# A change to a kernel

A Trainium2 kernel in Tile for eight cores. Each change is traced through the code before it is run; then its result is given, and at the end why.

## The inputs

From the reference program:

~~~python
D_MODEL = 2048
BATCH = 1
SEQ = 128
DEPTH = 1
DEC_BATCH = 1
DEC_SEQ = 256
PAST_LEN = 128
GRID_W = 64
N_HEADS = D_MODEL // 256
HEAD_DIM = 128
ATT_W = N_HEADS * HEAD_DIM
MAX_KH = 8
KW = 16
QB = 16
KSPAN = QB + KW
N_QBLK = GRID_W // QB
Q_BLOCK = 128
FNET_GROUPS = 4
FNET_GDIM = D_MODEL // 16
FNET_W = FNET_GROUPS * FNET_GDIM
HY_W = D_MODEL // 4
HYENA_ORDER = 2
FILTER_EMB = 33
FILTER_FF = 64
MIN_DECAY = math.log(1e-2) / 1.5
MAX_DECAY = math.log(1e-2) / 0.3
W_MIX = ATT_W + FNET_W + HY_W
OFF_Q = 0
OFF_K = OFF_Q + ATT_W
OFF_V = OFF_K + ATT_W
OFF_GA = OFF_V + ATT_W
OFF_UB = OFF_GA + ATT_W
OFF_GB = OFF_UB + FNET_W
OFF_HC = OFF_GB + FNET_W
OFF_GC = OFF_HC + 3 * HY_W
OFF_MG = OFF_GC + HY_W
N_IN = OFF_MG + 3 * D_MODEL
EPS = 1e-6
NEG = -1e30
kernel_name = 'hybrid_natten_fnet_hyena_dit_step'
_drawn_inputs = setup_float32
def setup_float32(seed: int = 0) -> dict:
    key = jax.random.key(0)
    ks = jax.random.split(key, 24)
    nrm = jax.random.normal
    f32 = jnp.float32
    return {
        'x_prompt': nrm(ks[0], (BATCH, SEQ, D_MODEL), f32),
        'x_sample': nrm(ks[1], (DEC_BATCH, DEC_SEQ, D_MODEL), f32),
        'cache_k': nrm(ks[2], (DEC_BATCH, DEPTH, PAST_LEN, N_HEADS, HEAD_DIM), f32),
        'cache_v': nrm(ks[3], (DEC_BATCH, DEPTH, PAST_LEN, N_HEADS, HEAD_DIM), f32),
        'c': nrm(ks[4], (DEC_BATCH, D_MODEL), f32),
        'c_ctx': nrm(ks[5], (D_MODEL,), f32),
        'norm_g': 1.0 + 0.01 * nrm(ks[6], (DEPTH, D_MODEL), f32),
        'w_ada': nrm(ks[7], (DEPTH, D_MODEL, 3 * D_MODEL), f32) * D_MODEL ** -0.5,
        'b_ada': 0.02 * nrm(ks[8], (DEPTH, 3 * D_MODEL), f32),
        'w_in': nrm(ks[9], (DEPTH, D_MODEL, N_IN), f32) * D_MODEL ** -0.5,
        'q_norm_g': 1.0 + 0.01 * nrm(ks[10], (DEPTH, HEAD_DIM), f32),
        'k_norm_g': 1.0 + 0.01 * nrm(ks[11], (DEPTH, HEAD_DIM), f32),
        'rpb': 0.1 * nrm(ks[12], (DEPTH, N_HEADS, 2 * MAX_KH - 1, 2 * KW - 1), f32),
        'conv_w': nrm(ks[13], (DEPTH, 3, 3 * HY_W), f32) * 3 ** -0.5,
        'conv_b': 0.02 * nrm(ks[14], (DEPTH, 3 * HY_W), f32),
        'f_w1': nrm(ks[15], (DEPTH, FILTER_EMB, FILTER_FF), f32) * FILTER_EMB ** -0.5,
        'f_b1': 0.1 * nrm(ks[16], (DEPTH, FILTER_FF), f32),
        'f_freq': 1.0 + 0.01 * nrm(ks[17], (DEPTH, FILTER_FF), f32),
        'f_w2': nrm(ks[18], (DEPTH, FILTER_FF, FILTER_FF), f32) * FILTER_FF ** -0.5,
        'f_b2': 0.1 * nrm(ks[19], (DEPTH, FILTER_FF), f32),
        'f_w3': nrm(ks[20], (DEPTH, FILTER_FF, HYENA_ORDER * 2 * HY_W), f32) * FILTER_FF ** -0.5,
        'hy_bias': 0.5 * nrm(ks[21], (DEPTH, HYENA_ORDER, HY_W), f32),
        'w_br': nrm(ks[22], (DEPTH, W_MIX, D_MODEL), f32) * ATT_W ** -0.5,
        'w_out': nrm(ks[23], (DEPTH, D_MODEL, D_MODEL), f32) * D_MODEL ** -0.5,
    }
def setup_float32(seed=0):
    import zlib
    import numpy as np
    out = dict(_drawn_inputs(seed))
    spreads = {}
    factors = {'cache_k': 19.197,
     'norm_g': 6.245,
     'b_ada': 2.699,
     'q_norm_g': 64.0,
     'k_norm_g': 27.076,
     'rpb': 52.583,
     'conv_b': 8.0,
     'f_freq': 8.0,
     'cache_v': 8.0}
    for name, (base, spread) in spreads.items():
        noise = np.random.default_rng([zlib.crc32(name.encode()), seed]).standard_normal(out[name].shape)
        drawn = base * np.exp(spread * noise) if base else spread * noise
        out[name] = __import__('jax').numpy.asarray(drawn.astype(out[name].dtype))
    for name, factor in factors.items():
        out[name] = (out[name] * factor).astype(out[name].dtype)
    return out
def setup_inputs():
    return {k: jnp.asarray(v).astype(jnp.bfloat16) for k, v in setup_float32(0).items()}
~~~

## The kernel

This version passes the check below.

~~~python
import math
import numpy as np
import concourse.bass as bass
from concourse import mybir
BF = mybir.dt.bfloat16
F32 = mybir.dt.float32
AF = mybir.ActivationFunctionType
OP = mybir.AluOpType
AX = mybir.AxisListType
G8 = [list(range(8))]
C8 = ("core_a", "core_b", "hbm")
OFF_Q, OFF_K, OFF_V, OFF_GA = 0, 1024, 2048, 3072
OFF_UB, OFF_GB, OFF_HC, OFF_GC, OFF_MG = 4096, 4608, 5120, 6656, 7168
TOK = ((0, 128, 0), (1, 128, 128), (2, 128, 256))
def input_shard_spec():
    return {
        "cache_k": (None, None, None, C8, None),
        "cache_v": (None, None, None, C8, None),
        "rpb": (None, C8, None, None),
        "hy_bias": (None, None, C8),
        "norm_g": (None, C8),
        "w_br": (None, None, C8),
        "w_out": (None, None, C8),
    }
def _mask():
    col = np.arange(64)
    cs = np.clip(col - 8, 0, 48)
    ok = (col[None] >= cs[:, None]) & (col[None] < cs[:, None] + 16)
    return np.where(np.concatenate([ok, ok], 0), 0.0, -1e30)
def _constants():
    a = np.arange(256)
    wk = math.pi * (a + 0.5) / 256
    C = np.cos(np.outer(a, wk))
    S = np.sin(np.outer(a, wk))
    p = np.arange(128)
    wp = math.pi * (p + 0.5) / 128
    Cp = np.cos(np.outer(p, wp))
    Sp = np.sin(np.outer(p, wp))
    def tiles(m):
        return m.reshape(2, 128, 256).transpose(1, 0, 2).reshape(128, 512)
    FC = np.cos(2 * np.pi * np.outer(a, a) / 256)
    FS = -np.sin(2 * np.pi * np.outer(a, a) / 256)
    big = np.concatenate(
        [tiles(C), tiles(S), Cp, Sp, tiles(C.T), tiles(S.T), tiles(FC), tiles(FS), np.eye(128), np.kron(np.eye(2), np.eye(64)[::-1]), _mask()], 1
    )
    cd = np.cos(2 * np.pi * np.outer(p, p) / 128)
    sd = np.sin(2 * np.pi * np.outer(p, p) / 128)
    z = []
    for L in (128, 256):
        t = np.linspace(0.0, 1.0, L, dtype=np.float32)[:, None]
        w = np.float32(2.0 * math.pi / L) * np.arange(L, dtype=np.float32)[:, None]
        f = np.linspace(1e-4, 15, 16, dtype=np.float32)[None]
        z.append(np.concatenate([t, np.cos(w * f), -np.sin(w * f)], -1))
    zT = np.concatenate(z, 0).T.astype(np.float32)
    dl = np.abs(np.linspace(math.log(1e-2) / 1.5, math.log(1e-2) / 0.3, 512, dtype=np.float32))
    tp = np.linspace(0.0, 1.0, 128, dtype=np.float32)
    ts = np.linspace(0.0, 1.0, 256, dtype=np.float32)
    dec = np.exp(-np.concatenate([tp, ts])[:, None] * dl).astype(np.float32)
    return big, np.concatenate([cd, sd], 1), zT, dec
def kernel(tc, ins, outs):
    nc = tc.nc
    import ml_dtypes
    from contextlib import ExitStack
    big, cdsd, zT, dec = _constants()
    bfa = ml_dtypes.bfloat16
    big_d = nc.inline_tensor(np.ascontiguousarray(big.astype(bfa)), name="c_big")
    cd_d = nc.inline_tensor(np.ascontiguousarray(cdsd.astype(bfa)), name="c_cd")
    zT_d = nc.inline_tensor(np.ascontiguousarray(zT), name="c_z")
    dec_d = nc.inline_tensor(np.ascontiguousarray(dec), name="c_dec")
    w_in = ins["w_in"][0]
    w_ada = ins["w_ada"][0].rearrange("(k p) n -> p k n", p=128)
    wr = w_in.rearrange("(k p) n -> p k n", p=128)
    ET = mybir.EngineType
    V, A, P_, TE = nc.vector, nc.scalar, nc.gpsimd, nc.tensor
    es = ExitStack()
    with es:
        W = es.enter_context(tc.sbuf_pool(name="w", bufs=1))
        PS = es.enter_context(tc.psum_pool(name="ps", bufs=8))
        es.enter_context(tc.manual_schedule(engines={ET.PE, ET.DVE, ET.Activation, ET.Pool, ET.SP}))
        def T(shape, dt=BF, name=None, tag=None):
            return W.tile(shape, dt, name=name, tag=tag or name)
        def Q(shape, dt=F32, name=None):
            return PS.tile(shape, dt, tag="ps", name=name)
        cb = T([128, 3648], BF, "cb")
        ident = cb[:, 3328:3456]
        t1 = T([32, 128], BF, "t1")
        t2 = T([8, 128], BF, "t2")
        t3 = T([4, 192], BF, "t3")
        t4 = T([4, 64], BF, "t4")
        zt = T([33, 384], F32, "zt")
        fw1b = T([33, 64], BF, "fw1b")
        fw2b = T([64, 64], BF, "fw2b")
        fw3 = T([64, 4, 64], BF, "fw3")
        dc = T([128, 3, 64], F32, "dc")
        hyb = T([1, 2, 64], BF, "hyb")
        xt = T([128, 3, 2048], BF, "xt")
        xsrc = [ins["x_prompt"][0], ins["x_sample"][0, 0:128], ins["x_sample"][0, 128:256]]
        tone = T([1, 2], F32, "tone")
        V.memset(tone[:], 0.0)
        A.activation(tone[:, 1:2], tone[:, 0:1], AF.Tanh)
        V.memset(t4[:], 0.0)
        nc.scalar.dma_start(out=t1[0:16, :], in_=ins["c"][0].rearrange("(k p) -> k p", p=128))
        nc.scalar.dma_start(out=t1[16:32, :], in_=ins["c_ctx"].rearrange("(k p) -> k p", p=128))
        nc.scalar.dma_start(out=t2[0:2, :], in_=ins["norm_g"][0].rearrange("(k p) -> k p", p=128))
        nc.sync.dma_start(out=cb[:, 3328:3648], in_=big_d[:, 3328:3648])
        for t in range(3):
            nc.sync.dma_start(out=xt[:, t, :], in_=xsrc[t])
        ps = nc.sync.partition_id()
        nc.sync.dma_start(
            out=t2[2:8, :],
            in_=ins["b_ada"][0].rearrange("(t n) -> t n", t=3)[:, bass.ds(ps * 256, 256)].rearrange("t (k p) -> t k p", p=128),
        )
        wada = {}
        for i, nm in ((1, "sc"), (0, "sh")):
            tl = [T([128, 8, 256], BF, "wada_%s%d" % (nm, h)) for h in range(2)]
            wada[nm] = lambda k, c, tl=tl: tl[k // 8][:, k % 8, c]
            for h in range(2):
                nc.sync.dma_start(out=tl[h][:], in_=w_ada[:, 8 * h : 8 * h + 8, bass.ds(ps * 256 + i * 2048, 256)])
        def chunks(name, nch, width, src, tags=None, gate=None):
            kc = 16 // nch
            tl = [T([128, kc, width], BF, "%s_%d" % (name, i), tags[i] if tags else None) for i in range(nch)]
            if gate is not None:
                V.tensor_copy(out=tl[0][0:1, 0, 0:1], in_=gate)
            for i in range(nch):
                for c, n, s in src:
                    nc.sync.dma_start(out=tl[i][:, :, c : c + n], in_=s[:, i * kc : i * kc + kc])
            return lambda k, c: tl[k // kc][:, k % kc, c]
        def col(off, step, n):
            return wr[:, :, bass.ds(ps * step + off, n)]
        wMG = [None] * 3
        wMG[0] = chunks("wMG0", 4, 256, [(0, 256, col(OFF_MG, 256, 256))])
        pp = nc.gpsimd.partition_id()
        mhalf = T([128, 3], F32, "mhalf")
        P_.memset(mhalf[:], -0.5)
        P_.memset(mhalf[:, 2:3], -1.0)
        cw = ins["conv_w"][0].rearrange("j (g n) -> j g n", g=3)
        cbias = ins["conv_b"].rearrange("j (g n) -> j g n", g=3)
        nc.gpsimd.dma_start(out=zt[:], in_=zT_d[:, :])
        nc.gpsimd.dma_start(out=fw1b[:], in_=ins["f_w1"][0])
        for i, nm in ((0, "f_b1"), (1, "f_freq"), (2, "f_b2")):
            nc.gpsimd.dma_start(out=t4[i : i + 1, :], in_=ins[nm][:, :])
        mod = T([128, 8, 2, 4], F32, "mod")
        cc0_ = tc.collective(replica_groups=G8, shared_outs=[mod[:]], sems=1)
        cc0 = cc0_.__enter__()
        ss = T([128, 3, 2], F32, "ss")
        NA = 1792
        junka = T([128, NA], F32, "junka", "wbr")
        junkb = T([128, 2048 - NA], F32, "junkb")
        rx = T([128, 3], F32, "rx")
        xT = T([128, 16, 384], BF, "xT")
        xs = T([128, 3, 256], BF, "xs")
        XN = [None] * 3
        def sq_a(t):
            A.activation(junka[:], xt[:, t, 0:NA], AF.Square, scale=2048.0**-0.5, accum_out=ss[:, t, 0:1])
        def sq_b(t):
            V.scalar_tensor_tensor(junkb[:], xt[:, t, NA:2048], 1.0 / 2048, xt[:, t, NA:2048], OP.mult, OP.mult, accum_out=ss[:, t, 1:2])
        def x_rms(t):
            V.scalar_tensor_tensor(rx[:, t : t + 1], ss[:, t, 0:1], 1e-6, ss[:, t, 1:2], OP.add, OP.add)
            P_.tensor_tensor(rx[:, t : t + 1], rx[:, t : t + 1], mhalf[:, 0:1], OP.pow)
        def x_scale(t):
            XN[t] = T([128, 2048], BF, "XN%d" % t, "kvall" if t % 2 else "tg")
            V.tensor_scalar(XN[t][:], xt[:, t, :], rx[:, t : t + 1], None, OP.mult)
        pts = {}
        def x_trans(t):
            for g in range(4):
                pt = Q([128, 4, 128], BF, "pt")
                for i in range(4):
                    k = g * 4 + i
                    TE.transpose(pt[:, i, :], XN[t][:, k * 128 : k * 128 + 128], ident)
                pts[t, g] = pt
        def x_evac(t):
            for g in range(4):
                dst = xT[:, g * 4 : g * 4 + 4, t * 128 : t * 128 + 128]
                if g != 3:
                    V.tensor_copy(out=dst, in_=pts[t, g][:])
                else:
                    A.copy(dst, pts[t, g][:])
        vec = T([128, 32], F32, "vec")
        th0 = T([128, 32], F32, "th0")
        s2 = T([128, 32], F32, "s2")
        sT = T([128, 16, 4], BF, "sT")
        hi = sT[:, :, 0:2].rearrange("p k v -> p v k")
        lo = sT[:, :, 2:4].rearrange("p k v -> p v k")
        s2v = s2[:].rearrange("p (v k) -> p v k", v=2)
        fw1 = T([33, 64], F32, "fw1")
        fw2 = T([64, 64], F32, "fw2")
        tp1 = Q([128, 32], BF, "tp1")
        TE.transpose(tp1[:], t1[:], ident[0:32, 0:32])
        sq_a(0)
        sq_b(0)
        V.tensor_copy(out=vec[:], in_=tp1[:])
        x_rms(0)
        nc.gpsimd.dma_start(out=t3[0:3, :].rearrange("j (g n) -> j g n", g=3), in_=cw[:, :, bass.ds(pp * 64, 64)])
        nc.gpsimd.dma_start(out=t3[3:4, :].rearrange("j (g n) -> j g n", g=3), in_=cbias[:, :, bass.ds(pp * 64, 64)])
        sq_a(1)
        sq_b(1)
        x_scale(0)
        A.activation(th0[:], vec[:], AF.Tanh, scale=0.5)
        x_rms(1)
        nc.gpsimd.dma_start(out=fw2b[:], in_=ins["f_w2"][0])
        nc.gpsimd.dma_start(out=fw3[:], in_=ins["f_w3"][0].rearrange("k (a n) -> k a n", a=4)[:, :, bass.ds(pp * 64, 64)])
        x_trans(0)
        V.scalar_tensor_tensor(s2[:], th0[:], 1.0, vec[:], OP.add, OP.mult)
        V.tensor_copy(out=hi, in_=s2v)
        V.tensor_tensor(lo, s2v, hi, OP.subtract)
        sq_a(2)
        sq_b(2)
        x_scale(1)
        A.copy(fw1[:], fw1b[:])
        x_evac(0)
        x_rms(2)
        nc.gpsimd.dma_start(out=dc[:], in_=dec_d[:, :].rearrange("(t p) n -> p t n", p=128)[:, :, bass.ds(pp * 64, 64)])
        nc.gpsimd.dma_start(out=hyb[:], in_=ins["hy_bias"][:, :, :])
        x_trans(1)
        x_scale(2)
        zero8 = T([128, 8], BF, "zero8")
        V.memset(zero8[:], 0.0)
        def ada(nm, dst):
            TE.matmul(dst[:].rearrange("p j v -> p (j v)"), wada[nm](0, slice(0, 128)), zero8[:], start=True, stop=False)
            for h in range(2):
                for j in range(2):
                    for k in range(8 * h, 8 * h + 8):
                        TE.matmul(dst[:, j, :], wada[nm](k, slice(j * 128, j * 128 + 128)), sT[:, k, :], start=False, stop=(j == 1 and k == 15))
        tp4 = Q([64, 4], BF, "tp4")
        TE.transpose(tp4[:], t4[:], ident[0:4, 0:4])
        tp2 = Q([128, 8], BF, "tp2")
        TE.transpose(tp2[:], t2[:], ident[0:8, 0:8])
        p1 = Q([64, 384], F32, "p1")
        TE.matmul(p1[:], fw1[:], zt[:], start=True, stop=True)
        v4 = T([64, 4], F32, "v4")
        V.tensor_copy(out=v4[:], in_=tp4[:])
        frq = T([64, 1], F32, "frq")
        V.tensor_scalar(frq[:], v4[:, 1:2], 1.0 / (2 * math.pi), None, OP.mult)
        v2 = T([128, 8], F32, "v2")
        V.tensor_copy(out=v2[:], in_=tp2[:])
        bsc1 = T([128, 2], F32, "bsc1")
        V.tensor_scalar(bsc1[:], v2[:, 4:6], 1.0, None, OP.add)
        x_evac(1)
        x_trans(2)
        MAGIC = 12582912.0
        def sin_layer(psum, bcol, out):
            a = T([64, 384], F32, "sa")
            V.tensor_scalar(a[:], psum, v4[:, bcol : bcol + 1], frq[:], OP.add, OP.mult)
            r = T([64, 384], F32, "sr")
            V.tensor_scalar(r[:], a[:], MAGIC, MAGIC, OP.add, OP.subtract)
            V.tensor_tensor(a[:], a[:], r[:], OP.subtract)
            A.activation(out, a[:], AF.Sin, scale=6.2831850)
        h1 = T([64, 384], F32, "h1")
        sin_layer(p1[:], 0, h1[:])
        snd = T([128, 2, 4], F32, "snd")
        a2 = T([128, 2, 2], F32, "a2")
        two = lambda ap: ap.unsqueeze(2).broadcast_to([128, 2, 2])
        ada1 = Q([128, 2, 4], F32, "ada1")
        ada("sc", ada1)
        V.scalar_tensor_tensor(a2[:], ada1[:, :, 0:2], 0.5, two(bsc1[:]), OP.mult, OP.add)
        V.scalar_tensor_tensor(a2[:], ada1[:, :, 2:4], 0.5, a2[:], OP.mult, OP.add)
        V.tensor_tensor(snd[:, :, 0:2], a2[:], two(v2[:, 0:2]), OP.mult)
        ada2 = Q([128, 2, 4], F32, "ada2")
        ada("sh", ada2)
        V.scalar_tensor_tensor(a2[:], ada2[:, :, 0:2], 0.5, two(v2[:, 2:4]), OP.mult, OP.add)
        V.scalar_tensor_tensor(snd[:, :, 2:4], ada2[:, :, 2:4], 0.5, a2[:], OP.mult, OP.add)
        n0 = cc0.remote_dma_broadcast_einops(
            mod[:].rearrange("p r j v -> p r (j v)"), snd[:].rearrange("p j v -> p (j v)"), remote_sem=cc0.sems[0], repeat="R p f -> S p R f"
        )
        cc0.wait_inc(cc0.sems[0], n0, acquire=[mod[:]])
        cc0_.__exit__(None, None, None)
        for t in range(3):
            P_.tensor_copy(out=xs[:, t, :], in_=xt[:, t, bass.ds(pp * 256, 256)])
        x_evac(2)
        A.copy(fw2[:], fw2b[:])
        tp3 = Q([128, 2, 4], BF, "tp3")
        TE.transpose(tp3[:, 0, :], t3[:, 0:128], ident[0:4, 0:4])
        TE.transpose(tp3[64:128, 1, :], t3[:, 128:192], ident[0:4, 0:4])
        v3 = T([128, 2, 4], F32, "v3")
        V.tensor_copy(out=v3[:, 0, :], in_=tp3[:, 0, :])
        V.tensor_copy(out=v3[64:128, 1, :], in_=tp3[64:128, 1, :])
        p2 = Q([64, 384], F32, "p2")
        TE.matmul(p2[:], fw2[:], h1[:], start=True, stop=True)
        wA = chunks("wA", 2, 128, [(0, 64, col(OFF_HC, 64, 64)), (64, 64, col(OFF_HC + 512, 64, 64))], gate=snd[0:1, 0, 2:3])
        nc.sync.dma_start(out=cb[:, 0:1280], in_=big_d[:, 0:1280])
        gq = T([128, 2, 128], BF, "gq")
        nc.sync.dma_start(out=gq[:, 0, :], in_=ins["q_norm_g"][0:1, :].broadcast_to([128, 128]))
        nc.sync.dma_start(out=gq[:, 1, :], in_=ins["k_norm_g"][0:1, :].broadcast_to([128, 128]))
        cdt = T([128, 2, 64], BF, "cdt")
        nc.sync.dma_start(
            out=cdt[:], in_=cd_d[:, :].rearrange("p (a n) -> p a n", a=2)[:, :, bass.ds((ps % 2) * 64, 64)]
        )
        ckv = T([128, 2, 128], BF, "ckv")
        bw = T([128, 219], BF, "bw")
        nc.sync.dma_start(out=ckv[:, 0, :], in_=ins["cache_k"][0, 0, :, 0, :])
        rp = ins["rpb"][:, :, :, :]
        for hf_, base in ((0, 5 * 31 + 15 - 63), (1, 4 * 31 + 15 - 63)):
            nc.sync.dma_start(out=bw[hf_ * 64 : hf_ * 64 + 64, :], in_=bass.AP(rp.tensor, base, [[1, 64], [1, 219]]))
        wqkv = chunks("wqkv", 4, 384, [(128 * i, 128, col(1024 * i, 128, 128)) for i in range(3)])
        nc.sync.dma_start(out=cb[:, 1280:3328], in_=big_d[:, 1280:3328])
        nc.sync.dma_start(out=ckv[:, 1, :], in_=ins["cache_v"][0, 0, :, 0, :])
        wB = chunks("wB", 2, 128, [(0, 64, col(OFF_GB, 64, 64)), (64, 64, col(OFF_HC + 1024, 64, 64))])
        wU = chunks("wU", 2, 128, [(0, 128, wr[:, :, bass.ds((ps // 2) * 128 + OFF_UB, 128)])])
        wC = chunks("wC", 1, 64, [(0, 64, col(OFF_GC, 64, 64))])
        wGA = chunks("wGA", 2, 128, [(0, 128, col(OFF_GA, 128, 128))])
        wMG[1] = chunks("wMG1", 4, 256, [(0, 256, col(OFF_MG + 2048, 256, 256))])
        hTk = [T([128, 384], BF, "hT%d" % k) for k in range(16)]
        for k in range(16):
            m = mod[:, k // 2, k % 2, :]
            if k % 8 in (1, 4, 6):
                A.activation(hTk[k][:, 128:384], xT[:, k, 128:384], AF.Identity, scale=m[:, 0:1], bias=m[:, 2:3])
                A.activation(hTk[k][:, 0:128], xT[:, k, 0:128], AF.Identity, scale=m[:, 1:2], bias=m[:, 3:4])
            else:
                V.tensor_scalar(hTk[k][:, 128:384], xT[:, k, 128:384], m[:, 0:1], m[:, 2:3], OP.mult, OP.add)
                V.tensor_scalar(hTk[k][:, 0:128], xT[:, k, 0:128], m[:, 1:2], m[:, 3:4], OP.mult, OP.add)
        h2 = T([64, 384], BF, "h2")
        sin_layer(p2[:], 2, h2[:])
        ones = T([128, 128], BF, "ones")
        P_.memset(ones[:], 1.0)
        onesf = T([128, 128], F32, "onesf")
        P_.memset(onesf[:], 1.0)
        identf = T([128, 128], F32, "identf")
        P_.tensor_copy(out=identf[:], in_=ident)
        kvall = T([128, 2, 8, 128], BF, "kvall")
        yall = T([128, 8, 2, 384], BF, "yall")
        mall = T([128, 2, 8, 384], BF, "mall", "xt")
        oall = T([128, 3, 8, 256], BF, "oall", "xT")
        cc = es.enter_context(
            tc.collective(replica_groups=G8, shared_outs=[kvall[:], yall[:], mall[:], oall[:]], sems=7)
        )
        def bcast(i, dst, src, pat="R p f -> S p R f"):
            n = cc.remote_dma_broadcast_einops(dst, src, remote_sem=cc.sems[i], repeat=pat)
            cc.wait_inc(cc.sems[i], n, acquire=[dst])
        def mmk(out, w, c0, n, ks=range(16)):
            for k in ks:
                TE.matmul(out, w(k, slice(c0, c0 + n)), hTk[k][:], start=(k == 0), stop=(k == 15))
        tg = T([128, 2, 3, 384], BF, "tg")
        pm = [Q([128, 384], F32, "pm") for j in range(2)]
        for k in range(16):
            for j in range(2):
                mmk(pm[j][:], wMG[0], j * 128, 128, [k])
        for j in range(2):
            A.activation(tg[:, j, 0, :], pm[j][:], AF.Tanh, scale=0.5)
        def conv(src, w, dst, lo_, hi_):
            A.activation(dst[lo_:hi_, :], src[lo_:hi_, :], AF.Identity, scale=w[lo_:hi_, 1:2], bias=w[lo_:hi_, 3:4])
            for s, e in ((0, 128), (128, 384)):
                V.scalar_tensor_tensor(dst[lo_:hi_, s + 1 : e], src[lo_:hi_, s : e - 1], w[lo_:hi_, 0:1], dst[lo_:hi_, s + 1 : e], OP.mult, OP.add)
                V.scalar_tensor_tensor(dst[lo_:hi_, s : e - 1], src[lo_:hi_, s + 1 : e], w[lo_:hi_, 2:3], dst[lo_:hi_, s : e - 1], OP.mult, OP.add)
        pA = Q([128, 384], F32, "pA")
        mmk(pA[:], wA, 0, 128, range(0, 6))
        hf = T([128, 3, 4, 64], F32, "hf")
        ha = T([128, 3, 256], BF, "ha")
        for t in range(3):
            p3 = Q([128, 4, 64], F32, "p3")
            TE.matmul(p3[:].rearrange("p a n -> p (a n)"), h2[:, t * 128 : t * 128 + 128], fw3[:].rearrange("k a n -> k (a n)"), start=True, stop=True)
            V.tensor_tensor(hf[:, t], p3[:], dc[:, t, :].unsqueeze(1).broadcast_to([128, 4, 64]), OP.mult)
            A.activation(ha[:, t, :], hf[:, t].rearrange("p a n -> p (a n)"), AF.Abs)
        mmk(pA[:], wA, 0, 128, range(6, 16))
        pn = Q([128, 2, 2], F32, "pn")
        for h in range(2):
            hc = slice(h * 128, h * 128 + 128)
            TE.matmul(pn[:, 0, h : h + 1], ha[:, 0, hc], ones[:, 0:1], start=True, stop=True)
            TE.matmul(pn[:, 1, h : h + 1], ha[:, 1, hc], ones[:, 0:1], start=True, stop=False)
            TE.matmul(pn[:, 1, h : h + 1], ha[:, 2, hc], ones[:, 0:1], start=False, stop=True)
        rn = T([128, 2, 2], F32, "rn")
        V.tensor_scalar(rn[:], pn[:], 1e-6, None, OP.add)
        V.reciprocal(rn[:], rn[:])
        prn = Q([128, 2, 256], F32, "prn")
        dgn = {}
        for l in range(2):
            for h in range(2):
                dgn[l, h] = T([128, 128], F32, "dg%d%d" % (l, h))
                V.tensor_scalar(dgn[l, h][:], identf[:], rn[:, l, h : h + 1], None, OP.mult)
        cA = T([128, 384], F32, "cA")
        conv(pA, v3[:, 0, :], cA, 0, 128)
        vb = T([64, 384], BF, "vb")
        A.copy(vb[:], cA[0:64, :])
        pck = Q([128, 128], BF, "pck")
        TE.transpose(pck[:], ckv[:, 0, :], ident)
        kT = T([128, 512], BF, "kT")
        A.copy(kT[:, 384:512], pck[:])
        bias = T([128, 2, 4, 64], F32, "bias")
        pbw = Q([128, 219], F32, "pbw")
        TE.matmul(pbw[:], cb[:, 3456:3584], bw[:], start=True, stop=True)
        cbs = lambda base, t: cb[:, base + t * 256 : base + t * 256 + 256]
        KF = T([128, 3, 2, 2, 64], F32, "KF")
        def filt(f):
            pk = Q([128, 2, 2, 64], F32, "pk")
            for q in range(2):
                if f == 0:
                    TE.matmul(pk[:, :, q, :], cb[:, 1024 + 128 * q : 1152 + 128 * q], kin[:, 0, :, q, :], start=True, stop=True)
                else:
                    for t in range(2):
                        TE.matmul(pk[:, :, q, :], cbs(512 * q, t)[:, (f - 1) * 128 : f * 128], kin[:, 1 + t, :, q, :], start=(t == 0), stop=(t == 1))
            A.activation(KF[:, f].rearrange("p a b n -> p (a b n)"), pk[:].rearrange("p a b n -> p (a b n)"), AF.Copy, scale=1.0 / (128 if f == 0 else 256))
        ym = T([128, 2, 384], BF, "ym")
        zk = T([128, 3, 64], BF, "zk")
        z1 = T([128, 384], BF, "z1")
        Pz = T([128, 3, 2, 64], BF, "Pz")
        def hy_tok(o):
            src = vb[:] if o == 0 else z1[64:128, :]
            lo_ = 0 if o == 0 else 64
            pz = Q([128, 3, 64], BF, "pz")
            for t in range(3):
                TE.transpose(pz[:, t, :], src[:, t * 128 : t * 128 + 128], ident[lo_ : lo_ + 64, lo_ : lo_ + 64])
            A.copy(zk[:], pz[:])
        def hy_mul(o):
            pZ = Q([128, 3, 2, 64], F32, "pZ")
            for q in range(2):
                TE.matmul(pZ[:, 0, q, :], cb[:, 1024 + 128 * q : 1152 + 128 * q], zk[:, 0, :], start=True, stop=True)
                for f in range(2):
                    for t in range(2):
                        TE.matmul(pZ[:, 1 + f, q, :], cbs(512 * q, t)[:, f * 128 : f * 128 + 128], zk[:, 1 + t, :], start=(t == 0), stop=(t == 1))
            m1 = T([128, 3, 2, 64], F32, "m1")
            m2 = T([128, 3, 2, 64], F32, "m2")
            V.tensor_tensor(m1[:], pZ[:], KF[:, :, o, 0, :].unsqueeze(2).broadcast_to([128, 3, 2, 64]), OP.mult)
            V.tensor_tensor(m2[:], pZ[:], KF[:, :, o, 1, :].unsqueeze(2).broadcast_to([128, 3, 2, 64]), OP.mult)
            V.tensor_tensor(Pz[:, :, 0, :], m1[:, :, 0, :], m2[:, :, 1, :], OP.subtract)
            V.tensor_tensor(Pz[:, :, 1, :], m1[:, :, 1, :], m2[:, :, 0, :], OP.add)
        def hy_inv(o):
            py = Q([128, 384], F32, "py")
            for q in range(2):
                ct0 = cbs(1280 + 512 * q, 0)
                ev = ct0.rearrange("p (t two) -> p t two", two=2)[:, :, 0]
                TE.matmul(py[64:128, 0:128], Pz[:, 0, q, :], ev, start=(q == 0), stop=(q == 1))
            for q in range(2):
                for f in range(2):
                    TE.matmul(py[64:128, 128:384], Pz[:, 1 + f, q, :], cbs(1280 + 512 * q, f), start=(q == 0 and f == 0), stop=(q == 1 and f == 1))
            return py
        pq = [Q([128, 384], F32, "pq%d" % t) for t in range(3)]
        def qkv_k(ks, ts=range(3)):
            for k in ks:
                for t in ts:
                    TE.matmul(pq[t][:], hTk[k][:, t * 128 : t * 128 + 128], wqkv(k, slice(0, 384)), start=(k == 0), stop=(k == 15))
        qkv_k(range(0, 3))
        for l in range(2):
            for h in range(2):
                TE.matmul(prn[:, l, h * 128 : h * 128 + 128], onesf[:], dgn[l, h][:], start=True, stop=True)
        kin = T([128, 3, 2, 2, 64], BF, "kin")
        for t in range(3):
            hft = hf[:, t].rearrange("p a n -> p (a n)")
            V.tensor_tensor(hft, hft, prn[:, min(t, 1), :], OP.mult)
            v = hf[:, t].rearrange("p (o d) n -> p o d n", o=2)
            V.tensor_tensor(kin[:, t, :, 0, :], v[:, :, 0, :], v[:, :, 1, :], OP.add)
            V.tensor_tensor(kin[:, t, :, 1, :], v[:, :, 0, :], v[:, :, 1, :], OP.subtract)
            if t < 2:
                V.tensor_tensor(kin[0:1, t, :, 0, :], v[0:1, :, 0, :], hyb[:], OP.add)
        hy_tok(0)
        qkv_k(range(3, 6))
        for f in range(3):
            filt(f)
        for i in range(2):
            o = 62 - 62 * i
            bv4 = bass.AP(pbw[:].tensor, pbw[:].offset + o, [list(pbw[:].ap[0]), [31, 4], [1, 64]])
            V.tensor_tensor(bias[:, i], bv4, cb[:, 3584:3648].unsqueeze(1).broadcast_to([128, 4, 64]), OP.add)
        qkv_k(range(6, 9))
        hy_mul(0)
        qkv_k(range(9, 12))
        py = hy_inv(0)
        V.tensor_tensor(z1[64:128, :], py[64:128, :], cA[64:128, :], OP.mult)
        qkvb = T([128, 3, 3, 128], BF, "qkvb")
        qT = T([128, 384], BF, "qT")
        sq = T([128, 128], F32, "sq")
        ssq = T([128, 3, 2], F32, "ssq")
        for t in range(3):
            qkv_k(range(12, 16), [t])
            for j in range(2):
                A.activation(sq[:], pq[t][:, j * 128 : j * 128 + 128], AF.Square, accum_out=ssq[:, t, j : j + 1])
            V.tensor_scalar(ssq[:, t], ssq[:, t], 1.0 / 128, 1e-6, OP.mult, OP.add)
            P_.tensor_tensor(ssq[:, t], ssq[:, t], mhalf[:, 0:2], OP.pow)
        for t in range(3):
            for j in range(2):
                V.scalar_tensor_tensor(
                    qkvb[:, t, j, :], pq[t][:, j * 128 : j * 128 + 128], ssq[:, t, j : j + 1], gq[:, j, :], OP.mult, OP.mult
                )
            A.copy(qkvb[:, t, 2, :], pq[t][:, 256:384])
        bcast(0, kvall[:], qkvb[:, 0, 1:3, :], "R p a f -> S p a R f")
        pB = Q([128, 384], F32, "pB")
        mmk(pB[:], wB, 0, 128, range(0, 8))
        hy_tok(1)
        mmk(pB[:], wB, 0, 128, range(8, 16))
        hy_mul(1)
        for t in range(3):
            pt2 = Q([128, 2, 128], BF, "pt2")
            TE.transpose(pt2[:, 0, :], qkvb[:, t, 0, :], ident)
            TE.transpose(pt2[:, 1, :], qkvb[:, t, 1, :], ident)
            V.tensor_copy(out=qT[:, t * 128 : t * 128 + 128], in_=pt2[:, 0, :])
            A.copy(kT[:, t * 128 : t * 128 + 128], pt2[:, 1, :])
        pU = Q([128, 384], F32, "pU")
        mmk(pU[:], wU, 0, 128)
        uT = T([128, 384], BF, "uT")
        A.copy(uT[:], pU[:])
        SC = 128**-0.5
        Pbs = []
        pSs = []
        for t in range(3):
            nk = 128 if t == 0 else 384
            pS = Q([128, 384], F32, "pS")
            TE.matmul(pS[:, 0:nk], qT[:, t * 128 : t * 128 + 128], kT[:, 0:128] if t == 0 else kT[:, 128:512], start=True, stop=True)
            pSs.append(pS)
        Ss, mxs, Es, sms = [], [], [], []
        for t in (1, 2, 0):
            nk = 128 if t == 0 else 384
            S = T([128, 384], F32, "S%d" % t)
            pS = pSs[t]
            if t == 0:
                A.mul(S[:, 0:128], pS[:, 0:128], SC)
            else:
                V.scalar_tensor_tensor(S[:, 0:256], pS[:, 0:256], SC, bias[:, t - 1].rearrange("p a n -> p (a n)"), OP.mult, OP.add)
                A.mul(S[:, 256:384], pS[:, 256:384], SC)
            mx = T([128, 1], F32, "mx%d" % t)
            V.tensor_reduce(mx[:], S[:, 0:nk], AX.X, OP.max, negate=True)
            E_ = S
            sme = T([128, 1], F32, "sme%d" % t)
            A.activation(E_[:, 0:nk], S[:, 0:nk], AF.Exp, bias=mx[:], accum_out=sme[:])
            Es.append((t, nk, E_, sme))
        Pb = [None] * 3
        for t, nk, E_, sme in Es:
            V.reciprocal(sme[:], sme[:])
            Pb[t] = T([128, 384], BF, "Pb%d" % t)
            V.tensor_scalar(Pb[t][:, 0:nk], E_[:, 0:nk], sme[:], None, OP.mult)
        cB = T([128, 384], F32, "cB")
        conv(pB, v3[:, 1, :], cB, 64, 128)
        thb = T([64, 384], F32, "thb")
        A.activation(thb[:], pB[0:64, :], AF.Tanh, scale=0.5)
        sgb = T([64, 384], F32, "sgb")
        V.scalar_tensor_tensor(sgb[:], thb[:], 1.0, pB[0:64, :], OP.add, OP.mult)
        pC = Q([128, 384], F32, "pC")
        mmk(pC[64:128, :], wC, 0, 64)
        thc = T([128, 384], F32, "thc")
        A.activation(thc[64:128, :], pC[64:128, :], AF.Tanh, scale=0.5)
        sgc = T([128, 384], F32, "sgc")
        V.scalar_tensor_tensor(sgc[64:128, :], thc[64:128, :], 1.0, pC[64:128, :], OP.add, OP.mult)
        py = hy_inv(1)
        pF = Q([128, 3, 128], F32, "pF")
        for t in range(3):
            TE.matmul(pF[:, t, :], uT[:, t * 128 : t * 128 + 128], cdt[:].rearrange("p a n -> p (a n)"), start=True, stop=True)
        fab = T([128, 3, 128], BF, "fab")
        A.activation(fab[:, 0, :], pF[:, 0, :], AF.Copy, scale=1.0 / 128)
        A.activation(fab[:, 1:3, :], pF[:, 1:3, :], AF.Copy, scale=1.0 / math.sqrt(256 * 128))
        z2 = T([128, 384], F32, "z2")
        V.tensor_tensor(z2[64:128, :], py[64:128, :], cB[64:128, :], OP.mult)
        V.scalar_tensor_tensor(ym[64:128, 1, :], z2[64:128, :], 0.5, sgc[64:128, :], OP.mult, OP.mult)
        pGA = Q([128, 384], F32, "pGA")
        mmk(pGA[:], wGA, 0, 128, range(0, 8))
        PT = T([128, 3, 256], BF, "PT")
        PTp = T([128, 128], BF, "PTp")
        for t in (1, 2, 0):
            nk = 128 if t == 0 else 384
            ptp = Q([128, 3, 128], BF, "ptp")
            for i in range(nk // 128):
                TE.transpose(ptp[:, i, :], Pb[t][:, i * 128 : i * 128 + 128], ident)
            if t == 0:
                V.tensor_copy(out=PTp[:], in_=ptp[:, 0, :])
            elif t == 1:
                V.tensor_copy(out=PT[:, :, (t - 1) * 128 : t * 128], in_=ptp[:])
            else:
                A.copy(PT[:, :, (t - 1) * 128 : t * 128], ptp[:])
        mmk(pGA[:], wGA, 0, 128, range(8, 16))
        pY = Q([128, 384], F32, "pY")
        for q in range(2):
            ev = cbs(2304 + 512 * q, 0).rearrange("p (t two) -> p t two", two=2)[:, :, 0]
            TE.matmul(pY[0:64, 0:128], fab[:, 0, q * 64 : q * 64 + 64], ev, start=(q == 0), stop=(q == 1))
        for q in range(2):
            for t in range(2):
                TE.matmul(pY[0:64, 128:384], fab[:, 1 + t, q * 64 : q * 64 + 64], cbs(2304 + 512 * q, t), start=(q == 0 and t == 0), stop=(q == 1 and t == 1))
        pO = Q([128, 384], F32, "pO")
        TE.matmul(pO[:, 0:128], qkvb[:, 0, 2, :], PTp[:], start=True, stop=True)
        for i in range(3):
            vv = qkvb[:, 1 + i, 2, :] if i < 2 else ckv[:, 1, :]
            TE.matmul(pO[:, 128:384], vv, PT[:, i, :], start=(i == 0), stop=(i == 2))
        tha = T([128, 384], F32, "tha")
        A.activation(tha[:], pGA[:], AF.Tanh, scale=0.5)
        V.scalar_tensor_tensor(ym[0:64, 1, :], pY[0:64, :], 0.5, sgb[:], OP.mult, OP.mult)
        sga = T([128, 384], F32, "sga")
        V.scalar_tensor_tensor(sga[:], tha[:], 1.0, pGA[:], OP.add, OP.mult)
        V.scalar_tensor_tensor(ym[:, 0, :], pO[:], 0.5, sga[:], OP.mult, OP.mult)
        bcast(1, yall[:].rearrange("p r a t -> p r (a t)"), ym[:].rearrange("p a t -> p (a t)"))
        wMG[2] = chunks("wMG2", 4, 256, [(0, 256, col(OFF_MG + 4096, 256, 256))], ["wMG0_%d" % i for i in range(4)])
        wbr = T([128, 8, 2, 256], BF, "wbr")
        br = ins["w_br"][0]
        nc.sync.dma_start(out=wbr[0:64, :, 1, :], in_=br[1024:1536].rearrange("(r p) n -> p r n", p=64))
        nc.sync.dma_start(out=wbr[64:128, :, 1, :], in_=br[1536:2048].rearrange("(r p) n -> p r n", p=64))
        tl_g = [T([128, 8, 256], BF, "wada_g%d" % h, "wada_sc%d" % h) for h in range(2)]
        wada["g"] = lambda k, c: tl_g[k // 8][:, k % 8, c]
        for h in range(2):
            nc.sync.dma_start(out=tl_g[h][:], in_=w_ada[:, 8 * h : 8 * h + 8, bass.ds(ps * 256 + 4096, 256)])
        nc.sync.dma_start(out=wbr[:, :, 0, :], in_=br[0:1024].rearrange("(r p) n -> p r n", p=128))
        tl_o = [T([128, 8, 256], BF, "wo%d" % h, "wada_sh%d" % h) for h in range(2)]
        wo_src = ins["w_out"][0].rearrange("(r j p) n -> p j r n", p=128, j=2)
        for h in range(2):
            nc.sync.dma_start(out=tl_o[h][:], in_=wo_src[:, h])
        nc.sync.dma_start(out=outs[2][0, 0].rearrange("p h d -> p (h d)"), in_=kvall[:, 0].rearrange("p h d -> p (h d)"))
        nc.sync.dma_start(out=outs[3][0, 0].rearrange("p h d -> p (h d)"), in_=kvall[:, 1].rearrange("p h d -> p (h d)"))
        for i in (1, 2):
            for j in range(2):
                pm_ = Q([128, 384], F32, "pm")
                mmk(pm_[:], wMG[i], j * 128, 128)
                A.activation(tg[:, j, i, :], pm_[:], AF.Tanh, scale=0.5)
                if i == 2 and j == 0:
                    pg = Q([128, 2, 4], F32, "pg")
                    ada("g", pg)
                    ge = T([128, 2, 4], F32, "ge")
                    V.tensor_copy(out=ge[:], in_=pg[:])
                    gc_ = T([128, 2, 2], F32, "gc_")
                    V.tensor_tensor(gc_[:], ge[:, :, 0:2], ge[:, :, 2:4], OP.add)
                    gcol = T([128, 2, 2], F32, "gcol")
                    bh = T([128, 2], F32, "bh")
                    V.tensor_scalar(bh[:], v2[:, 6:8], 0.5, None, OP.mult)
                    dgs = []
                    for jj in range(2):
                        V.tensor_scalar(gcol[:, jj, :], gc_[:, jj, :], 0.25, bh[:, jj : jj + 1], OP.mult, OP.add)
                    for v in range(2):
                        for jj in range(2):
                            dg = T([128, 128], F32, "dg%d%d" % (v, jj))
                            V.tensor_scalar(dg[:], identf[:], gcol[:, jj, v : v + 1], None, OP.mult)
                            dgs.append((v, jj, dg))
        gbc = T([128, 2, 256], F32, "gbc")
        pgb = Q([128, 2, 256], F32, "pgb")
        for v, jj, dg in dgs:
            TE.matmul(pgb[:, v, jj * 128 : jj * 128 + 128], onesf[:], dg[:], start=True, stop=True)
        A.copy(gbc[:].rearrange("p v n -> p (v n)"), pgb[:].rearrange("p v n -> p (v n)"))
        mg = T([128, 2, 384], BF, "mg")
        for j in range(2):
            b3 = [Q([128, 384], F32, "b%d" % i) for i in range(3)]
            cs_ = slice(j * 128, j * 128 + 128)
            for r in range(8):
                TE.matmul(b3[1][:], wbr[0:64, r, 1, cs_], yall[0:64, r, 1, :], start=(r == 0), stop=(r == 7))
                TE.matmul(b3[2][:], wbr[64:128, r, 1, cs_], yall[64:128, r, 1, :], start=(r == 0), stop=(r == 7))
            for r in range(8):
                TE.matmul(b3[0][:], wbr[:, r, 0, cs_], yall[:, r, 0, :], start=(r == 0), stop=(r == 7))
            g3 = [T([128, 384], F32, "g3%d" % i, "cA" if i == 0 else "cB" if i == 1 else "thc") for i in range(3)]
            for i in (1, 2):
                V.scalar_tensor_tensor(g3[i][:], tg[:, j, i, :], 1.0, b3[i][:], OP.add, OP.mult)
            V.tensor_tensor(g3[1][:], g3[1][:], g3[2][:], OP.add)
            V.scalar_tensor_tensor(g3[0][:], tg[:, j, 0, :], 1.0, b3[0][:], OP.add, OP.mult)
            V.tensor_tensor(mg[:, j, :], g3[0][:], g3[1][:], OP.add)
            bcast(2 + j, mall[:, j], mg[:, j, :])
        ob = T([128, 3, 256], BF, "ob")
        po = [Q([128, 256], F32, "po%d" % t) for t in range(3)]
        for j in range(2):
            for t in range(3):
                for r in range(8):
                    TE.matmul(po[t][:], mall[:, j, r, t * 128 : t * 128 + 128], tl_o[j][:, r, :], start=(j == 0 and r == 0), stop=(j == 1 and r == 7))
                if j == 1:
                    of = T([128, 256], F32, "of%d" % t)
                    V.tensor_tensor(of[:], po[t][:], gbc[:, 1 if t == 0 else 0, :], OP.mult)
                    V.tensor_tensor(ob[:, t, :], of[:], xs[:, t, :], OP.add)
                    bcast(4 + t, oall[:, t], ob[:, t, :])
                    dst = outs[0][0] if t == 0 else outs[1][0, (t - 1) * 128 : t * 128]
                    nc.sync.dma_start(out=dst, in_=oall[:, t].rearrange("p r n -> p (r n)"))
~~~

## The check

Each version is built for the chip and then run in the instruction-level simulator with its race detector on. The run must end, and the outputs must be finite and agree with the reference within bounds. A version can fail by a data race, a semaphore race, a deadlock, NaN or inf, wrong values, a read of memory that it has not written, or a refusal by the build. The simulator fills memory that was never written with NaN and refuses most reads of bytes that still belong to an earlier tile. Tile gives a tile its slot at its first write; tiles of one tag take their slots in the order in which the code first writes them, while other ready work may be reordered; a deadlock over slots is found when the kernel is built.

## Change 1, to the kernel above

~~~diff
--- before.py
+++ after.py
@@ -1,7 +1,8 @@
 import math
 import numpy as np
 import concourse.bass as bass
-from concourse import mybir
+from concourse import libnrt, mybir
+from concourse.kernels.custom_comms.operand import DstId, remote_transfer
 BF = mybir.dt.bfloat16
 F32 = mybir.dt.float32
 AF = mybir.ActivationFunctionType
@@ -320,6 +321,7 @@
         yall = T([128, 8, 2, 384], BF, "yall")
         mall = T([128, 2, 8, 384], BF, "mall", "xt")
         oall = T([128, 3, 8, 256], BF, "oall", "xT")
+        P_.memset(oall[:], 0.0)
         cc = es.enter_context(
             tc.collective(replica_groups=G8, shared_outs=[kvall[:], yall[:], mall[:], oall[:]], sems=7)
         )
@@ -641,6 +643,30 @@
                     of = T([128, 256], F32, "of%d" % t)
                     V.tensor_tensor(of[:], po[t][:], gbc[:, 1 if t == 0 else 0, :], OP.mult)
                     V.tensor_tensor(ob[:, t, :], of[:], xs[:, t, :], OP.add)
-                    bcast(4 + t, oall[:, t], ob[:, t, :])
-                    dst = outs[0][0] if t == 0 else outs[1][0, (t - 1) * 128 : t * 128]
-                    nc.sync.dma_start(out=dst, in_=oall[:, t].rearrange("p r n -> p (r n)"))
+        NODE = libnrt.TRN2_NUM_CORES_PER_NODE
+        for arm in tc.SwitchCoreId([ET.Pool], n=4 * NODE):
+            rank = arm.logical % 8
+            par = arm.node_id_4 & 1
+            phys = lambda lg: libnrt.logical_to_physical_core_id(lg, par, trn_type="TRN2")
+            to = phys(arm.logical - rank)
+            pa = libnrt.PhysicalAddress.from_phys(to)
+            for t in range(3):
+                mask = libnrt.get_dma_mask_from_physical(arm.pa.phys, to)
+                cc.remote_dma_fused(
+                    [
+                        remote_transfer(
+                            dst_ids=[DstId(rid=pa.rid, pnc=pa.pnc)],
+                            dma_engine_mask=mask,
+                            remote_sem=cc.sems[4 + t].sem,
+                            src=ob[:, t, :],
+                            dst=oall[:, t, rank, :],
+                        )
+                    ]
+                )
+            for t in range(3):
+                got = sum(bin(libnrt.get_dma_mask_from_physical(phys(arm.logical + r), to)).count("1") for r in range(8)) if rank == 0 else 0
+                if got:
+                    cc.wait_inc(cc.sems[4 + t], got, acquire=[oall[:, t]])
+        for t in range(3):
+            dst = outs[0][0] if t == 0 else outs[1][0, (t - 1) * 128 : t * 128]
+            nc.sync.dma_start(out=dst, in_=oall[:, t].rearrange("p r n -> p (r n)"))
~~~

### Trace

**Step 1. The diff, hunk by hunk.**
- Imports: `libnrt`, `DstId` and `remote_transfer` are added.
- `P_.memset(oall[:], 0.0)` is added after the `oall` tile (tag "xT", [128, 3, 8, 256] BF) and before `tc.collective(...)`.
- In the last loop, `bcast(4 + t, oall[:, t], ob[:, t, :])` and the output DMA leave the `j == 1` branch.
- A `tc.SwitchCoreId([ET.Pool], n=4 * NODE)` block is added. Each arm sends three transfers of `ob[:, t, :]` to `oall[:, t, rank, :]` on core `to`, using `cc.sems[4 + t]`, and waits only if `got` is non-zero.
- The three output DMAs on SP move after the block, unconditional on every core.

**Step 2. The memset: slot, size, engine.**
`xT` is 16*384*2 = 12288 bytes per partition and `oall` is 3*8*256*2 = 12288, so tag "xT" does not grow. The memset is now the first write of `oall`, so it takes the slot once `xT` is finished. The last readers of `xT` are the `hTk` operations, traced earlier on V and A. They need `mod`, whose wait `cc0.wait_inc` stands earlier on Pool.

Could the Pool queue block itself? The memset waits for V and A work that, as far as Pool goes, depends only on earlier Pool work, such as the `cc0` broadcast. The `x_evac(2)` operations need PE and V only. There is no cycle. A GpSimd memset of an SBUF tile is a legal operation.

**Step 3. Can the memset overwrite a peer's rows?**
On the rank 0 core, could a remote write into `oall[:, t, r, :]` land before the zeros? The memset precedes `tc.collective(... shared_outs=[..., oall[:]])`, which offers the tile to peers and so depends on earlier accesses to it. The distance is large too: a sender reaches its transfer only after `po` with j = 1, which needs `mall` from every core, including the rank 0 core. That core's `bcast(2)` and `bcast(3)` stand on Pool after the memset and after `bcast(0)`. Pool completion is not implied by issue, but the handshake on `oall` is the ordering that counts. No overlap follows from these lines.

**Step 4. The source `ob`.**
Before, each `ob[:, t, :]` was sent inside the loop. Now all three are written by V first: t = 0, 1, 2, at 512 bytes per partition each. Each transfer names `src=ob[:, t, :]`, so Tile sees a read after the V write. `ob` has no later writer. The source is [128, 256], and `oall[:, t, rank, :]` is [128, 256] at the same dtype. For rank 0 the row offset is 0, for rank 3 it is 3*256 elements, and for rank 7 it is 1792 to 2047. The eight senders cover eight disjoint rows.

**Step 5. Semaphore values.**
Sender r uses `get_dma_mask_from_physical(arm.pa.phys, to)`. The receiver sums the population counts over `phys(arm.logical + r)` for r = 0..7 with the same `to`. On the rank 0 arm `arm.logical - rank` is `arm.logical`, so the eight sources are exactly the group's members, itself included. The Trainium skill's DMA engine page says that each participating engine posts +1 as its data lands. If one engine of the mask gives one increment, `got` is the full total, and no partial value can satisfy the wait.

Semaphores 4, 5 and 6 carry one t each, and `sems=7` covers index 6. Is `.sem` with a handwritten mask counted this way inside the library? Those lines are not printed. The receiver's formula is at least the same function with the same arguments as the sender's.

**Step 6. Waits on the other seven cores.**
For rank 1, `got` is 0, so no `wait_inc` runs; the same holds for ranks 3 and 7. No transfer targets them either, because `to = phys(arm.logical - rank)` always names rank 0. Nothing waits for an increment that never comes, so there is no hang. No increment lacks its waiter on rank 0.

**Step 7. The final SP reads.**
`nc.sync.dma_start(out=dst, in_=oall[:, t]...)` runs on all cores.
- On rank 0 the arm's `acquire=[oall[:, t]]` precedes it in the trace, and the read depends on that acquire. The bytes are the eight gathered columns: 8*256 = 2048 wide, in rank order. They equal the former result.
- On rank 1 the last writer of `oall` is the memset. The read is of written bytes and is ordered after it, so NaN and an unwritten read are both excluded. The value is 0.0 in all 128*2048 elements for each t.
- Rank 7 behaves the same as rank 1.

**Step 8. Does anything restore those values?**
`outs[0][0]` and `outs[1][0, ...]` have no other writer. Before the change `bcast` used the pattern "R p f -> S p R f", so every core received all eight rows and stored the whole output. `input_shard_spec` names inputs only; no printed line restricts the result to one core's copy. `outs[2]` and `outs[3]` still come from the broadcast `kvall` on every core.

So seven of the eight copies of `outs[0]` and `outs[1]` now hold zeros, where the reference has x plus a gated term. Nothing in `x_prompt` or `x_sample` makes that small. Whether the comparison reads all eight copies or just the rank 0 copy is not printed.

**Step 9. Remaining places.**
`of`, `gbc` and `xs` are unchanged. PSUM use is unchanged: `po` is read by V as before. The arms involve only Pool, and SP reads follow. Removing the in-loop `bcast` removes its three waits on Pool, and the rank 0 waits replace them where data arrives.

**Step 10. Weighing.**
Ordering, slots and counts hold on the printed lines. The certain effect, on every schedule, is that ranks 1 to 7 store the zeros from the memset as their final outputs. If each core's output is compared, these are finite and far from the reference. If only the rank 0 copy is compared, the version passes; the riskiest access would then be the remote write into `oall`, closed by `cc.wait_inc(cc.sems[4 + t], got, acquire=[oall[:, t]])`. The forecast leans to wrong values.

Verdict before the run: it gives wrong values (chance of passing: 39 in 100).

### Result

The version passed the check.

## Why change 1 passed

A near version read memory that it had not written, or went out of bounds:

~~~text
concourse.bass_interp.WorkerFailure: Worker process crashed during simulation: 2 (exit code 1), 3 (exit code 1), 4 (exit code 1), 5 (exit code 1), 6 (exit code 1), 7 (exit code 1), 8 (exit code 1)
Worker 2 raised RuntimeError: Attempt to read data for sbuf tensor oall_510 (id: 101) accessed memory that's potentially conflicting with
- xT_162 (line 82, id: 33)
(The other workers' errors are in this exception's `raised`, and on stderr.)
~~~

From that version to this one:

~~~diff
--- before.py
+++ after.py
@@ -322,4 +322,5 @@
         mall = T([128, 2, 8, 384], BF, "mall", "xt")
         oall = T([128, 3, 8, 256], BF, "oall", "xT")
+        P_.memset(oall[:], 0.0)
         cc = es.enter_context(
             tc.collective(replica_groups=G8, shared_outs=[kvall[:], yall[:], mall[:], oall[:]], sems=7)
~~~

Only rank 0 receives the final gather: every arm sends to `phys(arm.logical - rank)`, and `got` is non-zero only for `rank == 0`. Yet the output DMAs after the block read `oall[:, t]` on all eight cores.

On the other seven cores no send arrives and no `acquire=[oall[:, t]]` is declared. There, `P_.memset(oall[:], 0.0)` is the only write of `oall`. Tile gives a tile its slot at its first write, so the memset takes tag "xT" over from `xT` and fills all the bytes the DMAs read.

The near version lacks exactly that line. Workers 2 to 8, seven in number, crash, and worker 1 is not listed. Of their errors only worker 2's is printed, on `oall_510` against `xT_162`. Worker 1 is likely rank 0. The rule, from the message and the stated check, is that most reads of bytes still belonging to an earlier tile are refused, this read of `oall` among them.

The kernel before the change was protected because `bcast(4 + t, oall[:, t], ob[:, t, :])` filled `oall` on every core.

On rank 0 the read after the join waits for the announced count. The other arms announce less, and the join pads them to the largest total, so no core hangs.

The zeros stored by seven cores did not fail the comparison. It therefore likely reads rank 0's copy, but no printed line says so.

On a chip. No chip run of this version is shown, and a pass in the simulator leaves that open.

The trace in hindsight. Step 10's forecast went wrong. Step 7 had established what matters: "The read is of written bytes and is ordered after it". Step 8 found that the set of compared copies "is not printed", yet step 10 put the forecast on zeros in the other seven being compared. The printed code pointed the other way: every send targets rank 0, only rank 0 has a count, and a memset was added solely so that the others could read `oall`. That suggests a gather to one core whose copy is the result.

Step 2's "whose wait `cc0.wait_inc` stands earlier on Pool" and step 9's "removes its three waits on Pool" are false. By default `wait_inc` executes nothing on Pool; later accesses of the acquired buffer wait. Step 2's "The `x_evac(2)` operations need PE and V only" is false too: group `g = 3` is an `A.copy`, and the `rx` behind `XN[2]` comes from a Pool `pow`. That work stands earlier, so its finding of no cycle is unaffected. Step 6 missed the join: on ranks 1 to 7 the SP read after it does depend on the largest count, which the join pads locally. Step 5's one increment per mask engine remains an assumption about unprinted library code, consistent with the pass.

To carry over. When a broadcast becomes a gather to one core but every core still reads the destination, check for a local first write on the cores that receive nothing. Do not count their unused output copies as a failure unless the check is known to compare them.
